# A change to a kernel

A Trainium2 kernel in raw Bass. Each change is traced through the code before it is run; then its result is given, and at the end why.

## The inputs

From the reference program:

~~~python
D_MODEL = 1024
BATCH = 1
SEQ = 1024
DEPTH = 1
CTX_LEN = 256
GRID_W = 64
MIX_WIDTH = D_MODEL
POOL_WIDTH = MIX_WIDTH // 2
POOL_GROUPS = 4
POOL_GROUP_W = POOL_WIDTH // POOL_GROUPS
POOL_WINDOWS = (2, 4, 8, 16)
GLA_WIDTH = MIX_WIDTH - POOL_WIDTH
GLA_HEADS = 4
GLA_DV = GLA_WIDTH // GLA_HEADS
GLA_DK = GLA_DV // 2
GLA_QK = GLA_HEADS * GLA_DK
GATE_RANK = 16
GATE_NORM = 16.0
CHUNK = 32
N_EXPERTS = 16
N_GROUPS = 4
EXPERTS_PER_GROUP = N_EXPERTS // N_GROUPS
TOP_K = 2
D_EXPERT = D_MODEL // 2
MOE_BLOCK = 128
N_MOD = 6
EPS = 1e-6
IN_SPLITS = (POOL_WIDTH, POOL_WIDTH + GLA_QK, POOL_WIDTH + 2 * GLA_QK,
             POOL_WIDTH + 2 * GLA_QK + GLA_WIDTH, POOL_WIDTH + 2 * GLA_QK + 2 * GLA_WIDTH)
IN_WIDTH = IN_SPLITS[-1] + 2 * GATE_RANK
kernel_name = "hybrid_pool_gla_moe_prefix_dit"
_drawn_inputs = setup_inputs
def setup_inputs(seed: int = 0) -> dict:
    key = jax.random.key(seed)
    ks = jax.random.split(key, 22)
    nrm = lambda kk, shape, scale: scale * jax.random.normal(kk, shape, jnp.float32)
    return {
        "x": nrm(ks[0], (BATCH, SEQ, D_MODEL), 1.0),
        "c": nrm(ks[1], (BATCH, D_MODEL), 1.0),
        "ctx": nrm(ks[2], (BATCH, CTX_LEN, D_MODEL), 1.0),
        "c_ctx": nrm(ks[3], (D_MODEL,), 1.0),
        "w_mod": nrm(ks[4], (DEPTH, D_MODEL, N_MOD * D_MODEL), 0.5 * D_MODEL ** -0.5),
        "b_mod": nrm(ks[5], (DEPTH, N_MOD * D_MODEL), 0.02),
        "norm1": 1.0 + nrm(ks[6], (DEPTH, D_MODEL), 0.05),
        "norm2": 1.0 + nrm(ks[7], (DEPTH, D_MODEL), 0.05),
        "w_in": nrm(ks[8], (DEPTH, D_MODEL, IN_WIDTH), D_MODEL ** -0.5),
        "w_gk2": nrm(ks[9], (DEPTH, 2, GATE_RANK, GLA_QK), GATE_RANK ** -0.5),
        "b_gk": nrm(ks[10], (DEPTH, 2, GLA_QK), 0.5),
        "w_pool": nrm(ks[11], (DEPTH, POOL_GROUPS, POOL_GROUP_W, POOL_GROUP_W), POOL_GROUP_W ** -0.5),
        "pool_scale": 1.0 + nrm(ks[12], (DEPTH, POOL_WIDTH), 0.1),
        "gla_gain": 1.0 + nrm(ks[13], (DEPTH, GLA_DV), 0.05),
        "w_out": nrm(ks[14], (DEPTH, MIX_WIDTH, D_MODEL), MIX_WIDTH ** -0.5),
        "w_router": nrm(ks[15], (D_MODEL, N_EXPERTS), D_MODEL ** -0.5),
        "router_bias": nrm(ks[16], (N_EXPERTS,), 0.01),
        "w1": nrm(ks[17], (DEPTH, N_EXPERTS, D_MODEL, D_EXPERT), D_MODEL ** -0.5),
        "w3": nrm(ks[18], (DEPTH, N_EXPERTS, D_MODEL, D_EXPERT), D_MODEL ** -0.5),
        "w2": nrm(ks[19], (DEPTH, N_EXPERTS, D_EXPERT, D_MODEL), D_EXPERT ** -0.5),
        "norm_f": 1.0 + nrm(ks[20], (D_MODEL,), 0.05),
    }
def setup_inputs(seed=0):
    import zlib
    import numpy as np
    out = dict(_drawn_inputs(seed))
    spreads = {}
    factors = {'ctx': 4.025, 'c_ctx': 4.714, 'gla_gain': 3.256}
    for name, (base, spread) in spreads.items():
        noise = np.random.default_rng([zlib.crc32(name.encode()), seed]).standard_normal(out[name].shape)
        drawn = base * np.exp(spread * noise) if base else spread * noise
        out[name] = __import__('jax').numpy.asarray(drawn.astype(out[name].dtype))
    for name, factor in factors.items():
        out[name] = (out[name] * factor).astype(out[name].dtype)
    return out
~~~

## The kernel

This version passes the check below. Parts that the changes do not touch are left out, as marked.

~~~python
from contextlib import ExitStack
import numpy as np
import concourse.bass as bass
from concourse import mybir
F32 = mybir.dt.float32
I32 = mybir.dt.int32
F32R = mybir.dt.float32r
ALU = mybir.AluOpType
ACT = mybir.ActivationFunctionType
AX = mybir.AxisListType
P = 128
D = 1024
KC = D // P
NX = 8
NCT = 2
NT = NX + NCT
# ... lines 17 to 22 left out
HALF = 512
HEADS = 4
DV = 128
DK = 64
QK = HEADS * DK
# ... lines 28 to 34 stand in the diff
MAXB = 31
NB = MAXB + 1
UNIT = KC * HALF
BIG = 1.0e30
def box_inverse_counts():
    out = np.zeros((NG, GRID_H + GRID_W), np.float32)
    for g, w in enumerate(WINDOWS):
        for base, n in ((0, GRID_H), (GRID_H, GRID_W)):
            i = np.arange(n)
            count = np.clip(i + w - w // 2, 0, n) - np.clip(i - w // 2, 0, n)
            out[g, base:base + n] = (1.0 / count).astype(np.float32)
    return out.reshape(1, -1)
def hybrid_block(nc, x, c, ctx_in, c_ctx, w_mod, b_mod, norm1, norm2, w_in, w_gk2, b_gk, w_pool,
                 pool_scale, gla_gain, w_out, w_router, router_bias, w1, w3, w2, norm_f, inv_counts, out):
    with ExitStack() as stack:
        def sb(name, shape, dt=F32):
            return stack.enter_context(nc.sbuf_tensor(name, shape, dt))
# ... lines 52 to 56 left out
        def at(off, pattern=None, n=None, **dims):
            v = arena[:, off:off + n]
            return v.rearrange(pattern, **dims) if pattern else v
        RING = 2
        LATE, SPARE = RING, RING + 1
        O_HX = RING * UNIT
        O_S = O_HX + KC * NT * P
        ring = [at(off, "p (k n) -> p k n", UNIT, k=KC) for off in (0, UNIT, O_S, O_S + UNIT)]
        state_in = at(O_S, "p (t d a n) -> p t d a n", NX * HALF, t=NX, d=2, a=2)
        hxT = at(O_HX, "p (k t) -> p k t", KC * NT * P, k=KC)
        O_F = O_S + NX * HALF
        O_Q = O_F + 4096
        qdec = at(O_Q, "p (t d a i) -> p t d a i", NX * HALF, t=NX, d=2, a=2)
        O_K = O_Q + NX * HALF
        kdec = at(O_K, "p (t d a i) -> p t d a i", NT * HALF, t=NT, d=2, a=2)
        O_V = O_K + NT * HALF
        vals = at(O_V, "p (t n) -> p t n", NT * HALF, t=NT)
        O_G = O_V + NT * HALF
# ... lines 75 to 90 stand in the diff
        mrow = at(O_G + 7 * HALF, None, HALF)[0:1]
        smask = at(O_K + NX * HALF, "p (h d n) -> p h d n", 1024, h=2, d=2)
        ssum = at(O_V + NX * HALF, "p (h n) -> p h n", HALF, h=2)
        onorm = at(O_V + NX * HALF + HALF, None, HALF)
        x2 = at(O_HX, "p (t n) -> p t n", NX * D, t=NX)
        g1b, a2b = (at(O_HX + NX * D + i * D, None, D) for i in range(2))
        s2b = at(O_F, None, D)
        hx2 = at(O_F + D, "p (s n) -> p s n", 2 * D, s=2)
        hx2T = at(O_F + 3 * D, None, D)
        cmpb = at(O_G, "p (b e) -> p b e", NB * NE, b=NB)
        onehot = at(O_G + D, "p (s n) -> p s n", 2 * NX * P, s=2 * NX)
# ... lines 102 to 126 left out
        y2 = at(O_Q + YS * D, "p (s n) -> p s n", YS * D, s=YS)
        fin = at(4 * D, "p (s n) -> p s n", 2 * D, s=2)
        sqf = at(6 * D, None, D)
        nfb = at(7 * D, None, D)
        ident = sb("ident", [P, P])
        mask = sb("mask", [P, 2, P])
        tri = sb("tri", [P, 2, P + 1])
        midc = sb("midc", [P, 2])
        small = sb("small", [P, 85])
        ktok = sb("ktok", [P, 2, 2, P])
# ... lines 137 to 143 stand in the diff
        expo = sb("expo", [P, 4])
        dec1 = sb("dec1", [P, NT, 2, 2])
        dec2 = sb("dec2", [P, NT, 2, 2])
# ... lines 147 to 153 left out
        w_rt = sb("w_rt", [P, KC, NE])
        bias_b = sb("bias_b", [P, NE])
        ps = stack.enter_context(nc.psum_tensor("ps", [P, 8, 512], F32))
        hx_dram = nc.dram_tensor("hx_rows", [NX * P, D], F32).ap()
# ... lines 158 to 164 stand in the diff
            proj_done ev_a ev_v pool_w_loaded
            kt_done kt_ready kv_done state_step state_saved s_chain
            sc_done sc_masked s_summed o_done osq_ready oss_ready opow_ready on_ready og_ready ot_done mixg_ready
# ... lines 168 to 174 left out
        S = {n: sem(n) for n in names}
        row_loaded = [sem(f"row_loaded{t}") for t in range(NT)]
        ring_loaded = [sem(f"ring_loaded{i}") for i in range(RING + 2)]
# ... lines 178 to 181 left out
        w_loaded, w_high, w_split = ([sem(f"{n}_{w}") for w in ("w1", "w3", "w2")] for n in ("w_loaded", "w_high", "w_split"))
# ... lines 183 to 186 left out
        def link(eng, chain, ins):
            name, count = chain
            count[0] += 1
            ins.then_inc(S[name], 1)
            eng.wait_ge(S[name], count[0])
# ... lines 192 to 199 left out
        def unit_src(u):
# ... lines 201 to 205 left out
            col = {"v": COL_V, "qk": COL_Q, "g": COL_G, "u": COL_U}[kind]
            return win_v[:, :, col:col + HALF]
        def unit_used(u):
            if u[0] == "mod" and u[1] < 4:
                return S["mod_used"], u[1] + 1
            if u[0] == "mod":
                return S["macc_ready"], u[1] - 3
            last = {"v": ("v", NT - 1), "qk": ("q", 1, 1), "g": ("g", NX - 1), "u": ("u", NG - 1, 1)}[u[0]]
            return S["proj_done"], group_no[last] + 1
# ... lines 215 to 226 stand in the diff
            on_act = g[0] == "g" or (g[0] == "v" and g[1] % 2 == 0) or (g[0] == "u")
            if on_act:
                na += 1
                evac[n] = ("ev_a", na)
            else:
                nv += 1
                evac[n] = ("ev_v", nv)
        group_no = {g: n for n, g in enumerate(groups)}
        def evacuated(g):
            s, v = evac[group_no[g]]
# ... lines 237 to 279 left out
        def _(sp):
            sp.dma_start(small_rows[0:8, :], c.rearrange("o (k p) -> (o k) p", p=P)).then_inc(S["small_loaded"], 16)
            sp.dma_start(small_rows[8:16, :], c_ctx.rearrange("(k p) -> k p", p=P)).then_inc(S["small_loaded"], 16)
            sp.dma_start(small_rows[16:24, :], norm1.rearrange("o (k p) -> (o k) p", p=P)).then_inc(S["small_loaded"], 16)
            sp.dma_start(small_rows[24:32, :], norm2.rearrange("o (k p) -> (o k) p", p=P)).then_inc(S["small_loaded"], 16)
# ... lines 285 to 294 stand in the diff
            def load_expert(e, turn, first=False):
                for j, w in enumerate((w1, w3, w2)):
                    n = 3 * turn + j
                    if first and n < 2:
                        sp.wait_ge(S["y_done"], 2 * (NX - 1) + j + 1)
                    elif first and n == 2:
                        sp.wait_ge(S["y_filled"], 16 * 2 * NX)
                        sp.wait_ge(S["x2_stored"], 16 * NX)
                        sp.wait_ge(S["hx2_ready"], NX)
                    elif not (first and n == 3):
                        sp.wait_ge(w_split[(j + 2) % 3], 2 * e - (2 if j == 0 else 0))
                        sp.sem_inc(S["split_seen"], 1)
                    if not (first and turn == 0):
                        sp.wait_ge(w_loaded[j], 16 * e)
# ... lines 309 to 316 left out
            for done in w_split:
                sp.wait_ge(done, 2 * NE)
            sp.dma_start(x2, x_dram.rearrange("(t p) n -> p t n", p=P)).then_inc(S["x2_back"], 16)
            for t in range(NX):
                sp.wait_ge(S["fout_ready"], t + 1)
                sp.dma_start(out[0, t * P:(t + 1) * P, :], fin[:, t % 2, :]).then_inc(stored[t % 2], 16)
            for par in range(2):
                sp.wait_ge(stored[par], 16 * NX // 2)
        @block.gpsimd
        def _(pool):
# ... lines 327 to 358 left out
            for d in range(2):
                pool.dma_start(w_gk[16 * d:16 * d + 16, d, :], w_gk2[0, d]).then_inc(S["gk_loaded"], 16)
            pool.dma_start(w_gk[32:33, :, :], b_gk).then_inc(S["gk_loaded"], 16)
            pool.dma_start(w_r[:, :, :], win_v[:, :, COL_R:COL_R + RANK2]).then_inc(S["rw_loaded"], 16)
# ... lines 363 to 376 left out
            for i in range(8):
# ... lines 378 to 380 left out
                pool.wait_ge(S["mrow_ready"], i + 1)
# ... lines 382 to 429 left out
            for t in range(NX):
                pool.wait_ge(S["fss_ready"], t + 1)
                link(pool, bc, pool.tensor_scalar(stat[:, NT + t:NT + t + 1], stat[:, t:t + 1], 1.0 / D, EPS, ALU.mult, ALU.add))
                pool.tensor_tensor(stat[:, 2 * NT + t:2 * NT + t + 1], stat[:, NT + t:NT + t + 1], expo[:, 0:1], ALU.pow)\
                    .then_inc(S["fpow_ready"], 1)
                pool.wait_ge(S["fpow_ready"], t + 1)
                if t + YS < NX:
# ... lines 437 to 469 stand in the diff
                act.wait_ge(S["proj_done"], n + 1)
            def decays(t):
                act.wait_ge(S["lg_min"], 2 * (t + 1))
                act.activation(absl[:, t % 2, :], absl[:, t % 2, :], ACT.Exp, scale=-1.0).then_inc(S["lg_exp"], 1)
                act.wait_ge(S["lg_exp"], t + 1)
                act.activation(absl[:, t % 2, :], absl[:, t % 2, :], ACT.Ln, bias=1.0).then_inc(S["lg_ln"], 1)
            def decay_exp(t):
                act.wait_ge(S["cum_done"], t + 1)
                for d in range(2):
                    cum = ps[:, 5 + d, 0:2 * (P + 1)].rearrange("p (a i) -> p a i", a=2)
                    if t < NX:
                        act.activation(qdec[:, t, d], cum[:, :, 0:P], ACT.Exp)
                    act.activation(kdec[:, t, d], cum[:, :, 0:P], ACT.Exp, scale=-1.0)
                    end = P - 1 if d == 0 else 0
# ... lines 484 to 506 stand in the diff
                    if n >= 1:
                        act.wait_ge(S["kv_done"], n)
                    act.activation(ktok[:, :, :, :].rearrange("p d a n -> p (d a n)"), ps[:, 4, :], ACT.Copy).then_inc(S["kt_ready"], 1)
                if 1 <= n <= NX:
                    m = group_no[("g", n - 1)]
# ... lines 512 to 521 stand in the diff
            def turned_out(u, h):
                act.wait_ge(S["hx2_turned"], 2 * u + h + 1)
                if h == 0 and u >= 1:
                    act.wait_ge(S["logit_done"], u)
                act.activation(hx2T[:, h * HALF:(h + 1) * HALF], ps[:, 7, :], ACT.Copy).then_inc(S["hx2T_ready"], 1)
            def mixed_pool(g):
                for h in range(2):
                    act.wait_ge(S["mixp_done"], 2 * g + h + 1)
                    act.activation(uT[:, g, h * HALF:(h + 1) * HALF], ps[:, 5 + h, :], ACT.Copy,
                                   scale=small[:, 80 + g:81 + g]).then_inc(S["mixp_ready"], 1)
            def logits_out(u):
                act.wait_ge(S["rl_turned"], u + 1)
                act.activation(logit[:, u, :], ps[:, 7, P:P + NE], ACT.Copy).then_inc(S["rl_out"], 1)
            for t in range(NX + 2):
# ... lines 536 to 545 left out
                if t < NX:
                    for h in range(2):
                        act.wait_ge(S["o_done"], t + 1)
                        act.activation(sqg[:, h, :], ps[:, 2 + h, 0:256], ACT.Square).then_inc(S["osq_ready"], 1)
# ... lines 550 to 554 left out
                if t < NX:
                    act.wait_ge(S["ot_done"], t + 1)
                    act.activation(gate[:, t, :], ps[:, 4, :], ACT.Copy, scale=small[:, 84:85]).then_inc(S["mixg_ready"], 1)
                if 1 <= t <= NX:
# ... lines 559 to 562 left out
                    act.activation(hx2[:, w % 2, :], x2[:, w, :], ACT.Square, accum_out=stat[:, w:w + 1]).then_inc(S["ss2_ready"], 1)
                    for blk in (NE + w, NE + NX + w):
                        act.dma_start(y_dram[blk * P:(blk + 1) * P, :], x2[:, w, :]).then_inc(S["y_filled"], 16)
                    act.dma_start(x_dram[w * P:(w + 1) * P, :], x2[:, w, :]).then_inc(S["x2_stored"], 16)
                if t >= 2:
                    act.wait_ge(S["logit_done"], u + 1)
                    act.activation(rlT[:, :], ps[0:NE, 7, 0:P], ACT.Copy).then_inc(S["rl_ready"], 1)
# ... lines 570 to 574 left out
            def high(j, base, k):
                act.activation(half_of(j, w_hi[j][:, :], k), half_of(j, raw[:, bass.ds(base, UNIT)], k), ACT.Copy).then_inc(w_high[j], 1)
# ... lines 577 to 582 left out
            def turn_out(b):
                act.wait_ge(S["x_turned"], b + 1)
                act.activation(xTh[:, :], ps[:, 0:2, :].rearrange("p h n -> p (h n)"), ACT.Copy).then_inc(S["xh_ready"], 1)
            def gate_up(b):
                act.wait_ge(S["l1a"], b + 1)
                act.activation(hsil, ps[:, 2, :], ACT.Silu).then_inc(S["silu_done"], 1)
# ... lines 589 to 644 left out
            for t in range(NX):
                act.wait_ge(S["fin_add"], 2 * (t + 1))
                if t >= 1:
                    act.wait_ge(S["fss_ready"], t)
# ... lines 649 to 662 stand in the diff
                dve.tensor_tensor(mod[:, 0:2, :, w], ps[:, 4, 0:32].rearrange("p (s k w) -> p s k w", s=2, w=2)[:, :, :, w],
                                  b_cols[:, 0:2, :], ALU.add).then_inc(S["mod_added"], 1)
            dve.wait_ge(S["mod_added"], 2)
            for w in range(2):
# ... lines 667 to 693 stand in the diff
                ins.then_inc(S["macc_ready"], 1)
            def late_row(i):
                dve.wait_ge(S["mrow_done"], i + 1)
                dve.wait_ge(S["bmod_loaded"], 16 * (i + 1))
                if i >= 1:
                    dve.wait_ge(S["mrow_stored"], 16 * i)
                ins = dve.tensor_tensor(mrow, ps[0:1, 7, :], bmod_row, ALU.add)
                if i in (4, 5):
                    link(dve, mc, ins)
                    dve.wait_ge(S["n2_loaded"], 16 * (i - 3))
                    ins = dve.scalar_tensor_tensor(out=mrow, in0=mrow, scalar=1.0,
                                                   in1=norm2_row, op0=ALU.add, op1=ALU.mult)
                ins.then_inc(S["mrow_ready"], 1)
            def min_and_abs(t):
                dve.wait_ge(S["lg_done"], t + 1)
                dve.tensor_scalar(minl[:, t % 2, :], ps[:, 4, :], 0.0, None, ALU.min).then_inc(S["lg_min"], 1)
# ... lines 710 to 730 stand in the diff
                    h = w // 2
                    for part in range(2):
# ... lines 733 to 735 left out
                    link(dve, sc, dve.tensor_copy(boxa[:, 8:8 + GRID_H, :], uT[:, g, :].rearrange("p (r w) -> p r w", w=GRID_W)))
                    yield
                    src, dst, L = boxa, boxb, 2
                    while L <= w:
# ... lines 740 to 742 left out
                        src, dst, L = dst, src, 2 * L
# ... lines 744 to 752 left out
                    src, dst, L = wide, wide2, 2
                    while L <= w:
                        lo, n = 8 - h, GRID_W + w - L
                        link(dve, sc, dve.tensor_tensor(dst[:, :, lo:lo + n], src[:, :, lo:lo + n],
                                                        src[:, :, lo + L // 2:lo + L // 2 + n], ALU.add))
                        src, dst, L = dst, src, 2 * L
                        yield
                    link(dve, sc, dve.tensor_tensor(
                        dst[:, :, 0:GRID_W], src[:, :, 8 - h:8 - h + GRID_W],
                        icnt[:, g, GRID_H:].unsqueeze(1).broadcast_to([P, GRID_H, GRID_W]), ALU.mult))
                    ug = uT[:, g, :].rearrange("p (r w) -> p r w", w=GRID_W)
                    dve.tensor_tensor(ug, dst[:, :, 0:GRID_W], ug, ALU.subtract).then_inc(S["pooled"], 1)
# ... lines 765 to 776 stand in the diff
                    a, gr = g[1], g[2]
# ... lines 778 to 784 stand in the diff
                        else:
                            qd = qdec[:, t0:t0 + m, d, a, :]
                            ins = dve.scalar_tensor_tensor(out=qd, in0=proj_out, scalar=DK ** -0.5, in1=qd,
                                                           op0=ALU.mult, op1=ALU.mult)
                    ins.then_inc(S["ev_v"], 1)
                    for _ in range(3):
                        next(pooling, None)
            link(dve, sc, dve.tensor_tensor(dec[:, :, :, :].rearrange("p t d a -> p (t d a)"), dec1[:, :, :, :].rearrange("p t d a -> p (t d a)"),
                                            dec2[:, :, :, :].rearrange("p t d a -> p (t d a)"), ALU.mult))
            for n, tt in enumerate(steps()):
# ... lines 795 to 821 left out
            def residual(u, h):
                cols = slice(h * HALF, (h + 1) * HALF)
                dve.wait_ge(S["y_done"], 2 * u + h + 1)
                dve.tensor_tensor(hx2[:, u % 2, cols], ps[:, 5 + h, :], g1b[:, cols], ALU.mult).then_inc(S["gated"], 1)
                dve.wait_ge(S["gated"], 2 * u + h + 1)
                dve.tensor_tensor(x2[:, u, cols], x2[:, u, cols], hx2[:, u % 2, cols], ALU.add).then_inc(S["x2_ready"], 1)
            for t in range(NX + 1):
                u = t - 1
                if t < NX:
                    dve.wait_ge(S["sc_done"], t + 1)
                    for h in range(2):
                        dve.tensor_tensor(smask[:, h].rearrange("p d (a i) -> p d a i", a=2), ps[:, h, :].rearrange("p (d a i) -> p d a i", d=2, a=2),
                                          mask[:, :, :].unsqueeze(2).broadcast_to([P, 2, 2, P]), ALU.mult).then_inc(S["sc_masked"], 1)
# ... lines 835 to 837 left out
                    dve.tensor_tensor(ssum, smask[:, :, 0, :], smask[:, :, 1, :], ALU.add).then_inc(S["s_summed"], 1)
                if t >= 1:
                    if u == 0:
                        dve.wait_ge(S["bcast_loaded"], 48)
                    dve.wait_ge(row_loaded[u], 32)
# ... lines 843 to 846 left out
                if t < NX:
                    dve.wait_ge(S["osq_ready"], 2 * t + 2)
                    dve.tensor_reduce(ost[:, 0:4], sqg.rearrange("p h (a n) -> p (h a) n", a=2), AX.X, ALU.add).then_inc(S["oss_ready"], 1)
# ... lines 850 to 853 left out
                    for h in range(2):
                        dve.tensor_tensor(on[:, :, h, :], ps[:, 2 + h, 0:256].rearrange("p (a n) -> p a n", a=2),
                                          ost[:, 8 + 2 * h:10 + 2 * h].unsqueeze(2).broadcast_to([P, 2, DV]), ALU.mult).then_inc(S["on_ready"], 1)
                    dve.wait_ge(S["on_ready"], 2 * t + 2)
                    dve.tensor_tensor(onorm, onorm, gate[:, t, :], ALU.mult).then_inc(S["og_ready"], 1)
                if t >= 1:
# ... lines 860 to 863 left out
                    dve.tensor_tensor(hx2[:, u % 2, :], hx2[:, u % 2, :], s2b, ALU.add).then_inc(S["hx2_ready"], 1)
            rc = ("r_chain", [0])
            v = lambda ins: link(dve, rc, ins)
            R = rt
# ... lines 868 to 898 left out
            v(dve.tensor_tensor(R["sel"][:, 4:, :], R["oh1"], R["oh2"], ALU.add))
# ... lines 900 to 921 left out
            first = R["base"].rearrange("p o e -> p (o e)")
# ... lines 923 to 980 left out
            def weigh(b, s, pair):
                dve.wait_ge(S["l2_done"], b + 1)
                dve.wait_ge(y_stored[s], 16 * pair + 16)
                for h in range(2):
                    cols = slice(h * HALF, (h + 1) * HALF)
                    dve.scalar_tensor_tensor(out=ysb[:, s, cols], in0=ps[:, 6 + h, :], scalar=slot_w[:, bass.ds(b, 1)],
                                             in1=g2b[:, cols], op0=ALU.mult, op1=ALU.mult).then_inc(S["y_ready"], 1)
# ... lines 988 to 1022 left out
            for t in range(NX + 1):
                if t < NX:
# ... lines 1025 to 1027 left out
                    for k, buf in enumerate((y1, y2)):
                        dve.tensor_tensor(x2[:, t, :], x2[:, t, :], buf[:, t % YS, :], ALU.add).then_inc(S["fin_add"], 1)
                        dve.wait_ge(S["fin_add"], 2 * t + k + 1)
                if t >= 1:
# ... lines 1032 to 1037 left out
                    dve.scalar_tensor_tensor(out=fin[:, u % 2, :], in0=x2[:, u, :], scalar=stat[:, 2 * NT + u:2 * NT + u + 1],
                                             in1=nfb, op0=ALU.mult, op1=ALU.mult).then_inc(S["fout_ready"], 1)
        @block.tensor
        def _(pe):
            pe.wait_ge(S["small_loaded"], 16 * 7)
            pe.wait_ge(S["consts"], 2)
# ... lines 1044 to 1097 stand in the diff
                else:
                    kind, a, gr = g
                    w = unit_ready(pe, ("u" if kind == "u" else "qk", 0))
                    col = {"q": 0, "k": QK, "u": 0}[kind] + a * P
                    t0, m = tok_groups[gr]
                    for k in range(KC):
                        ins = pe.matmul(ps[:, bank, 0:m * P], w[:, k, col:col + P], hxT[:, k, t0 * P:(t0 + m) * P],
# ... lines 1105 to 1119 stand in the diff
                    for a in range(2):
                        col = (2 * d + a) * P
                        ins = pe.matmul(ps[:, 5 + d, a * (P + 1):(a + 1) * (P + 1)], spl[:, t % 2, col:col + P], tri[:, d, :],
                                        start=True, stop=True)
# ... lines 1124 to 1145 stand in the diff
                    for a in range(2):
                        ins = pe.transpose(ps[:, 4, (2 * d + a) * P:(2 * d + a + 1) * P], kdec[:, steps()[n][d], d, a, :], ident[:, :])
                ins.then_inc(S["kt_done"], 1)
            turn_k(0)
            for n, tt in enumerate(steps()):
# ... lines 1151 to 1167 left out
            pe.wait_ge(S["ev_a"], na)
            pe.wait_ge(S["mrow_ready"], 8)
# ... lines 1170 to 1234 left out
            def turn_logits(u):
                pe.wait_ge(S["rl_ready"], u + 1)
                pe.transpose(ps[:, 7, P:P + NE], rlT[:, :], ident[0:NE, 0:NE]).then_inc(S["rl_turned"], 1)
# ... lines 1238 to 1287 left out
            with pe.Fori(0, NB // 2) as pair:
                i = pair * 2
                for s in range(2):
                    with pe.If(i + s < nb):
                        b = i + s
                        e, _ = entry(pe, b)
# ... lines 1294 to 1303 left out
                        for q, done in enumerate(("l1b", "l1c")):
                            for k in range(KC):
                                if k == 0:
                                    pe.wait_ge(w_split[1], 2 * e + (q + 1))
                                col = k * HALF + q * 256
# ... lines 1309 to 1319 left out
                        for k in range(4):
# ... lines 1321 to 1324 left out
                            for h in range(2):
                                col = k * D + h * HALF
# ... lines 1327 to 1354 left out
~~~

## The check

Each version is built for the chip and then run in the instruction-level simulator with its race detector on. The run must end, and the outputs must be finite and agree with the reference within bounds. A version can fail by a data race, a semaphore race, a deadlock, NaN or inf, wrong values, a read of memory that it has not written, or a refusal by the build. The simulator fills memory that was never written with NaN and refuses most reads of bytes that still belong to an earlier tile. The race detector takes semaphore waits and drains, with what follows from them, as order. Queue order serves between TensorE's matmuls and transposes, except in the row-tile case below; on another engine it does not order a compute instruction's write after an earlier compute instruction's read, whatever the distance. It also counts as data races, when nothing orders them, two engines on one PSUM bank and 32-partition quadrant, reads included; two matmuls from different row tiles of one tiling mode into one bank and quadrant; and two Pool instructions in which different Q7 cores both read or both write the same 16 partitions, the cores being counted from each operand's start partition. A wait on an engine's compute instruction covers its earlier compute instructions. Most reads of SBUF or PSUM bytes last written under another tensor's name are refused, padding included.

## Change 1, to the kernel above

~~~diff
--- before.py
+++ after.py
@@ -28,7 +28,8 @@
 RANK2 = 32
 GATE_NORM = 16.0
 COL_U, COL_Q, COL_V, COL_G, COL_R = 0, HALF, HALF + 2 * QK, 2 * HALF + 2 * QK, 3 * HALF + 2 * QK
-R_TOK = NT * P // 4
+LAG_L, LAG_C = 4, 6
+R_STEPS = {3: (0, 4), 7: (4, 4), 9: (8, 2)}
 MID = P // 2
 NE = 16
 NGR = 4
@@ -75,16 +76,20 @@
         gate = at(O_G, "p (t n) -> p t n", NX * HALF, t=NX)
         O_U = O_G + NX * HALF
         uT = at(O_U, "p (g t) -> p g t", NG * NX * P, g=NG)
-        rows = at(O_K, "p (s n) -> p s n", NT * D, s=NT)
+        ROWS = NT - 1
+        rows_at = [O_Q + t * D for t in range(ROWS)] + [O_F]
+        assert O_Q + ROWS * D == O_V
+        rows = [at(off, None, D) for off in rows_at]
         absl = at(O_G, "p (s n) -> p s n", 1024, s=2)
         minl = at(O_G + 1024, "p (s n) -> p s n", 1024, s=2)
         spl = at(O_G + 2048, "p (s n) -> p s n", 1024, s=2)
-        mod_rows = at(O_G, None, 4 * HALF)[0:2]
-        rT = at(O_U, None, NT * P)[0:33]
-        w_r = at(O_U + 1280, "p (k n) -> p k n", KC * RANK2, k=KC)
-        w_gk = at(O_U + 1536, "p (d n) -> p d n", 2 * QK, d=2)[0:33]
-        small_rows = at(O_U + 2048, None, P)[0:85]
-        sq0 = at(O_U + 2176, None, D)
+        mod_rows = at(O_G, None, 4 * HALF)
+        w_r = at(O_U, "p (k n) -> p k n", KC * RANK2, k=KC)
+        sq0 = at(O_U + 256, None, D)
+        small_rows = at(O_U + 1280, None, P)[0:85]
+        silu_p = at(O_U + 1408, "p (k n) -> p k n", KC * RANK2, k=KC)
+        w_gk = at(O_U + 2304, "p (d n) -> p d n", 2 * QK, d=2)[0:33]
+        rT = at(O_U + 2816, None, NT * P)[0:33]
         boxa = at(O_F, "p (r w) -> p r w", 2048, r=32)
         boxb = at(O_F + 2048, "p (r w) -> p r w", 2048, r=32)
         macc = at(O_G + 6 * HALF, None, HALF)
@@ -137,7 +142,8 @@
         sqg = ktok[:, :, :, :].rearrange("p h a n -> p h (a n)")
         rlT = sb("rlT", [NE, P])
         logit = sb("logit", [P, NX, NE])
-        silu_c = sb("silu_c", [P, KC, 2])
+        silu_c = sb("silu_c", [P, KC])
+        sel = sb("sel", [P, 2])
         mod = sb("mod", [P, 2, KC, 2])
         a1 = sb("a1", [P, KC, 2])
         stat = sb("stat", [P, 4 * NT + 8])
@@ -158,7 +164,7 @@
         x_dram = nc.dram_tensor("x_rows", [NX * P, D], F32).ap()
         y_dram = nc.dram_tensor("y_rows", [NB * P, D], F32).ap()
         m_dram = nc.dram_tensor("mod_rows_dram", [8, HALF], F32).ap()
-        names = """consts small_loaded small_turned small_ready silu_ready mod_used mod_row mod_turned mod_added mod_ready
+        names = """consts pads_ready silu_copied small_loaded small_turned small_ready silu_ready mod_used mod_row mod_turned mod_added mod_ready
             macc_ready mrow_done mrow_ready m_chain n2_loaded bmod_loaded mrow_stored bcast_loaded g2_loaded nf_loaded
             ss_ready pow_ready scaled turned hx_a hx_v
             rw_loaded gk_loaded r_done rT_ready lg_done lg_min lg_exp lg_ln sp_ready cum_done cum_read
@@ -215,12 +221,19 @@
         def unit_ready(eng, u):
             eng.wait_ge(ring_loaded[unit_slot[u]], 16 * (unit_turn[u] + 1))
             return ring[unit_slot[u]]
-        EARLY = 7
         tok_groups = [(0, 4), (4, 4), (8, 2)]
         groups = ([("v", t) for t in range(NT)] + [("u", p, g) for p in range(NG) for g in range(2)]
                   + [("k", a, g) for g in range(3) for a in range(2)] + [("q", a, g) for g in range(2) for a in range(2)]
                   + [("g", t) for t in range(NX)])
         PB = 4
+        def bank_of(n):
+            return n % 2 if n < NT else n % PB
+        def bank_before(n):
+            if n < NT:
+                return n - 2
+            return {NT: -1, NT + 1: -1}.get(n, n - PB)
+        def rows_of(n):
+            return R_STEPS.get(n, (0, 0))
         evac = {}
         na = nv = 0
         for n, g in enumerate(groups):
@@ -285,10 +298,19 @@
             sp.dma_start(small_rows[32:80, :], b_mod.rearrange("o (k p) -> (o k) p", p=P)).then_inc(S["small_loaded"], 16)
             sp.dma_start(small_rows[80:84, :], pool_scale.rearrange("o (k p) -> (o k) p", p=P)).then_inc(S["small_loaded"], 16)
             sp.dma_start(small_rows[84:85, :], gla_gain).then_inc(S["small_loaded"], 16)
+            def load_rows(t):
+                if t == NT - 1:
+                    sp.wait_ge(S["mod_used"], 4)
+                src = x[0, t * P:(t + 1) * P, :] if t < NX else ctx_in[0, (t - NX) * P:(t - NX + 1) * P, :]
+                sp.dma_start(rows[t], src).then_inc(row_loaded[t], 16)
             for n, (u, slot) in enumerate(units):
                 before = [v for v, at_slot in units[:n] if at_slot == slot]
-                if u == ("v", 0):
-                    sp.wait_ge(row_loaded[NT - 1], 16)
+                if u == ("mod", 3):
+                    load_rows(0)
+                    load_rows(1)
+                if u == ("u", 0):
+                    for t in range(2, NT):
+                        load_rows(t)
                 if before:
                     sp.wait_ge(*unit_used(before[-1]))
                 sp.dma_start(ring[slot], unit_src(u)).then_inc(ring_loaded[slot], 16)
@@ -437,33 +459,27 @@
                     gather_results(t + YS)
         @block.scalar
         def _(act):
-            def row_src(t):
-                return x[0, t * P:(t + 1) * P, :] if t < NX else ctx_in[0, (t - NX) * P:(t - NX + 1) * P, :]
             act.wait_ge(S["small_ready"], 1)
-            act.activation(silu_c[:, :, :], small[:, 0:16].rearrange("p (w k) -> p k w", w=2), ACT.Silu)\
+            act.wait_ge(S["pads_ready"], 1)
+            act.activation(silu_p[:, :, 0:2], small[:, 0:16].rearrange("p (w k) -> p k w", w=2), ACT.Silu)\
                 .then_inc(S["silu_ready"], 1)
-            act.wait_ge(ring_loaded[1], 16)
-            for t in range(NT):
-                act.dma_start(rows[:, t, :], row_src(t)).then_inc(row_loaded[t], 16)
+            act.activation(silu_c[:, :], small[:, 0:8], ACT.Silu).then_inc(S["silu_copied"], 1)
+            act.preload_act_table_set("natural_log_exp_and_others")
             def square(t):
                 act.wait_ge(row_loaded[t], 16)
-                act.activation(sq0, rows[:, t, :], ACT.Square, accum_out=stat[:, t:t + 1])\
+                act.activation(sq0, rows[t], ACT.Square, accum_out=stat[:, t:t + 1])\
                     .then_inc(S["ss_ready"], 1)
                 act.wait_ge(S["ss_ready"], t + 1)
-            for t in range(EARLY):
-                square(t)
-            for j in range(4):
+            def mod_out(j):
                 act.wait_ge(S["mod_used"], j + 1)
-                act.activation(mod_rows[:, j * HALF:(j + 1) * HALF], ps[0:2, 4 + j, :], ACT.Copy).then_inc(S["mod_row"], 1)
-            for t in range(NT):
-                if t + EARLY < NT:
-                    square(t + EARLY)
+                act.activation(mod_rows[:, j * HALF:(j + 1) * HALF], ps[:, 4 + j, :], ACT.Copy).then_inc(S["mod_row"], 1)
+            def hx_out(t):
                 if t == 0:
                     act.wait_ge(S["mod_ready"], 2)
                 which = 0 if t < NX else 1
                 act.wait_ge(S["turned"], t + 1)
                 for k in range(4, KC):
-                    ins = act.activation(hxT[:, k, t * P:(t + 1) * P], ps[:, 2 * (t % 2) + 1, (k - 4) * P:(k - 3) * P],
+                    ins = act.activation(hxT[:, k, t * P:(t + 1) * P], ps[:, 3, (k - 4) * P:(k - 3) * P],
                                          ACT.Identity, bias=mod[:, 0, k, which:which + 1], scale=a1[:, k, which:which + 1])
                 ins.then_inc(S["hx_a"], 1)
             def ev(n):
@@ -484,23 +500,30 @@
                     act.activation(dec2[:, t, d, :], cum[:, :, end], ACT.Exp)
                     ins = act.activation(dec1[:, t, d, :], cum[:, :, P], ACT.Exp)
                 ins.then_inc(S["cum_read"], 1)
-            act.preload_act_table_set("natural_log_exp_and_others")
-            decays(0)
-            for t in range(NT):
-                if t + 1 < NT:
-                    decays(t + 1)
-                if t % 2 == 0:
-                    n = group_no[("v", t)]
-                    ev(n)
-                    if t == 0:
-                        act.wait_ge(S["turned"], NT)
-                    act.activation(vals[:, t, :], ps[:, n % PB, :], ACT.Copy).then_inc(S["ev_a"], 1)
-                decay_exp(t)
-            for n, g in enumerate(groups):
-                if g[0] == "u":
-                    ev(n)
-                    act.activation(uT[:, g[1], g[2] * HALF:(g[2] + 1) * HALF], ps[:, n % PB, :], ACT.Copy)\
+            for j in range(3):
+                mod_out(j)
+            square(0)
+            square(1)
+            mod_out(3)
+            hx_out(0)
+            square(2)
+            for n in range(NT + 9):
+                if n + 1 < NT:
+                    hx_out(n + 1)
+                g = groups[n - 1]
+                if n >= 1 and g[0] == "v" and g[1] % 2 == 0:
+                    ev(n - 1)
+                    act.activation(vals[:, g[1], :], ps[:, bank_of(n - 1), :], ACT.Copy).then_inc(S["ev_a"], 1)
+                if n >= 1 and g[0] == "u":
+                    ev(n - 1)
+                    act.activation(uT[:, g[1], g[2] * HALF:(g[2] + 1) * HALF], ps[:, bank_of(n - 1), :], ACT.Copy)\
                         .then_inc(S["ev_a"], 1)
+                if n + 3 < NT:
+                    square(n + 3)
+                if 0 <= n - LAG_C - 1 < NT:
+                    decay_exp(n - LAG_C - 1)
+                if 0 <= n - LAG_L - 1 < NT:
+                    decays(n - LAG_L - 1)
             for n in range(NT + 1):
                 if n < NT:
                     act.wait_ge(S["kt_done"], n + 1)
@@ -512,10 +535,10 @@
                     ev(m)
                     if n == 1:
                         act.wait_ge(S["mrow_stored"], 16 * 8)
-                    act.activation(gate[:, n - 1, :], ps[:, m % PB, :], ACT.Silu).then_inc(S["ev_a"], 1)
+                    act.activation(gate[:, n - 1, :], ps[:, bank_of(m), :], ACT.Silu).then_inc(S["ev_a"], 1)
             act.wait_ge(S["proj_done"], len(groups))
             for t in range(NX):
-                act.dma_start(x2[:, t, :], row_src(t)).then_inc(row_loaded[t], 16)
+                act.dma_start(x2[:, t, :], x[0, t * P:(t + 1) * P, :]).then_inc(row_loaded[t], 16)
             for first, dst in ((0, g1b), (4, a2b), (2, s2b)):
                 act.dma_start(dst, m_dram[first:first + 2, :].rearrange("(o k) p -> o (k p)", o=1).partition_broadcast(P))\
                     .then_inc(S["bcast_loaded"], 16)
@@ -649,14 +672,24 @@
                 act.activation(sqf, x2[:, t, :], ACT.Square, accum_out=stat[:, t:t + 1]).then_inc(S["fss_ready"], 1)
         @block.vector
         def _(dve):
+            dve.memset(silu_p, 0.0).then_inc(S["pads_ready"], 1)
             dve.wait_ge(S["small_turned"], 1)
             dve.tensor_copy(small[:, :], ps[:, 7, 0:85]).then_inc(S["small_ready"], 1)
+            dve.wait_ge(S["consts"], 2)
+            dve.tensor_reduce(sel[:, :], ident[:, :].rearrange("p (g w) -> p w g", g=4)[:, 0:2, :], AX.X, ALU.add).then_inc(S["pads_ready"], 1)
             def scale_rows(t):
                 dve.wait_ge(S["pow_ready"], t + 1)
-                dve.tensor_scalar(rows[:, t, :], rows[:, t, :], stat[:, 2 * NT + t:2 * NT + t + 1], None, ALU.mult)\
+                dve.tensor_scalar(rows[t], rows[t], stat[:, 2 * NT + t:2 * NT + t + 1], None, ALU.mult)\
                     .then_inc(S["scaled"], 1)
-            for t in range(EARLY):
-                scale_rows(t)
+            def hx_out(t):
+                which = 0 if t < NX else 1
+                dve.wait_ge(S["turned"], t + 1)
+                for k in range(4):
+                    ins = dve.tensor_scalar(hxT[:, k, t * P:(t + 1) * P], ps[:, 2, k * P:(k + 1) * P],
+                                            a1[:, k, which:which + 1], mod[:, 0, k, which:which + 1], ALU.mult, ALU.add)
+                ins.then_inc(S["hx_v"], 1)
+            scale_rows(0)
+            scale_rows(1)
             dve.wait_ge(S["mod_turned"], 1)
             b_cols = small[:, 32:80].rearrange("p (s k) -> p s k", s=N_MOD)
             for w in range(2):
@@ -667,27 +700,18 @@
                 dve.scalar_tensor_tensor(out=a1[:, :, w], in0=mod[:, 1, :, w], scalar=1.0, in1=small[:, 16:24],
                                          op0=ALU.add, op1=ALU.mult).then_inc(S["mod_ready"], 1)
             dve.wait_ge(S["mod_ready"], 2)
-            for t in range(NT):
-                if t + EARLY < NT:
-                    scale_rows(t + EARLY)
-                which = 0 if t < NX else 1
-                dve.wait_ge(S["turned"], t + 1)
-                for k in range(4):
-                    ins = dve.tensor_scalar(hxT[:, k, t * P:(t + 1) * P], ps[:, 2 * (t % 2), k * P:(k + 1) * P],
-                                            a1[:, k, which:which + 1], mod[:, 0, k, which:which + 1], ALU.mult, ALU.add)
-                ins.then_inc(S["hx_v"], 1)
-            dve.wait_ge(S["r_done"], 1)
-            for g in range(4):
-                dve.tensor_copy(rT[0:32, g * R_TOK:(g + 1) * R_TOK], ps[RANK2 * g:RANK2 * (g + 1), 5, 0:R_TOK]).then_inc(S["rT_ready"], 1)
+            dve.wait_ge(S["silu_copied"], 1)
+            hx_out(0)
+            scale_rows(2)
             sc = ("s_chain", [0])
             mc = ("m_chain", [0])
             def late_sum(i):
                 w = unit_ready(dve, ("mod", 4 + i))
                 for k in range(KC):
                     if k == 0:
-                        ins = dve.tensor_scalar(macc, w[:, k, :], silu_c[:, k, 0:1], None, ALU.mult)
+                        ins = dve.tensor_scalar(macc, w[:, k, :], silu_c[:, k:k + 1], None, ALU.mult)
                     else:
-                        ins = dve.scalar_tensor_tensor(out=macc, in0=w[:, k, :], scalar=silu_c[:, k, 0:1],
+                        ins = dve.scalar_tensor_tensor(out=macc, in0=w[:, k, :], scalar=silu_c[:, k:k + 1],
                                                        in1=macc, op0=ALU.mult, op1=ALU.add)
                     if k < KC - 1:
                         link(dve, mc, ins)
@@ -710,21 +734,17 @@
                 dve.wait_ge(S["lg_min"], 2 * t + 1)
                 dve.scalar_tensor_tensor(out=absl[:, t % 2, :], in0=minl[:, t % 2, :], scalar=-2.0, in1=ps[:, 4, :],
                                          op0=ALU.mult, op1=ALU.add).then_inc(S["lg_min"], 1)
-            min_and_abs(0)
-            for t in range(NT):
-                if t + 1 < NT:
-                    min_and_abs(t + 1)
+            def rank_out(n):
+                first, count = rows_of(n)
+                dve.wait_ge(S["r_done"], 1 + list(R_STEPS).index(n))
+                for c in range(count):
+                    dve.tensor_copy(rT[0:32, (first + c) * P:(first + c + 1) * P], ps[RANK2 * c:RANK2 * (c + 1), 7, 0:P])\
+                        .then_inc(S["rT_ready"], 1)
+            def softplus(t):
                 dve.wait_ge(S["lg_ln"], t + 1)
                 if t >= 2:
                     dve.wait_ge(S["cum_done"], t - 1)
                 dve.tensor_tensor(spl[:, t % 2, :], absl[:, t % 2, :], minl[:, t % 2, :], ALU.subtract).then_inc(S["sp_ready"], 1)
-                if t % 2 == 1:
-                    n = group_no[("v", t)]
-                    dve.wait_ge(S["proj_done"], n + 1)
-                    dve.tensor_copy(vals[:, t, :], ps[:, n % PB, :]).then_inc(S["ev_v"], 1)
-                    if t >= 3:
-                        late_row(t // 2 - 1)
-                    late_sum(t // 2)
             def pool_steps():
                 dve.wait_ge(S["pool_w_loaded"], 64)
                 for g, w in enumerate(WINDOWS):
@@ -765,12 +785,29 @@
                     dve.wait_ge(S["pooled"], g + 1)
                     yield
             pooling = pool_steps()
-            for i in range(4, 8):
-                late_row(i)
-                if i < 7:
-                    late_sum(i + 1)
-                for _ in range(3):
-                    next(pooling, None)
+            for n in range(NT + 8):
+                if n + 1 < NT:
+                    hx_out(n + 1)
+                if n - 1 in R_STEPS:
+                    rank_out(n - 1)
+                if 1 <= n <= NT and n % 2 == 0:
+                    dve.wait_ge(S["proj_done"], n)
+                    dve.tensor_copy(vals[:, n - 1, :], ps[:, bank_of(n - 1), :]).then_inc(S["ev_v"], 1)
+                if n + 3 < NT:
+                    scale_rows(n + 3)
+                if 0 <= n - LAG_C < NT:
+                    softplus(n - LAG_C)
+                if 0 <= n - LAG_L - 1 < NT:
+                    min_and_abs(n - LAG_L - 1)
+                if n >= 3 and n % 2 == 1:
+                    i = (n - 3) // 2
+                    if i >= 1:
+                        late_row(i - 1)
+                    late_sum(i)
+                if n >= NT + 4:
+                    for _ in range(3):
+                        next(pooling, None)
+            late_row(7)
             dve.wait_ge(S["cum_read"], NT)
             for n, g in enumerate(groups):
                 if g[0] in "kq":
@@ -778,7 +815,7 @@
                     t0, m = tok_groups[gr]
                     dve.wait_ge(S["proj_done"], n + 1)
                     for d in range(2):
-                        proj_out = ps[:, n % PB, 0:m * P].rearrange("p (t i) -> p t i", i=P)
+                        proj_out = ps[:, bank_of(n), 0:m * P].rearrange("p (t i) -> p t i", i=P)
                         if g[0] == "k":
                             kd = kdec[:, t0:t0 + m, d, a, :]
                             ins = dve.tensor_tensor(kd, proj_out, kd, ALU.mult)
@@ -1044,54 +1081,59 @@
             pe.transpose(ps[:, 7, 0:85], small_rows[:, :], ident[0:85, 0:85]).then_inc(S["small_turned"], 1)
             def turn_rows(t):
                 pe.wait_ge(S["scaled"], t + 1)
-                if t >= 2:
-                    pe.wait_ge(S["hx_a"], t - 1)
-                    pe.wait_ge(S["hx_v"], t - 1)
+                if t >= 1:
+                    pe.wait_ge(S["hx_a"], t)
+                    pe.wait_ge(S["hx_v"], t)
                 for k in range(KC):
-                    ins = pe.transpose(ps[:, 2 * (t % 2) + k // 4, (k % 4) * P:(k % 4 + 1) * P],
-                                       rows[:, t, k * P:(k + 1) * P], ident[:, :])
+                    ins = pe.transpose(ps[:, 2 + k // 4, (k % 4) * P:(k % 4 + 1) * P],
+                                       rows[t][:, k * P:(k + 1) * P], ident[:, :])
                 ins.then_inc(S["turned"], 1)
             def modulation(j):
                 w = unit_ready(pe, ("mod", j))
                 if j == 3:
                     pe.wait_ge(S["small_ready"], 1)
                 for k in range(KC):
-                    ins = pe.matmul(ps[0:2, 4 + j, :], silu_c[:, k, :], w[:, k, :], start=(k == 0), stop=(k == KC - 1))
+                    g = k % 4
+                    ins = pe.matmul(ps[RANK2 * g:RANK2 * (g + 1), 4 + j, :], silu_p[:, k, :], w[:, k, :], start=(k < 4), stop=(k >= 4))
                 ins.then_inc(S["mod_used"], 1)
             def turn_mod(j):
                 pe.wait_ge(S["mod_row"], j + 1)
                 for m in range(4):
                     col = 8 * j + 2 * m
-                    ins = pe.transpose(ps[:, 4, col:col + 2], mod_rows[:, j * HALF + m * P:j * HALF + (m + 1) * P], ident[0:2, 0:2])
+                    ins = pe.matmul(ps[:, 4, col:col + 2], mod_rows[:, j * HALF + m * P:j * HALF + (m + 1) * P], sel[:, :],
+                                    start=True, stop=True)
                 if j == 3:
                     ins.then_inc(S["mod_turned"], 1)
             pe.wait_ge(S["silu_ready"], 1)
             for j in range(4):
                 modulation(j)
-            turn_rows(0)
-            turn_rows(1)
+            pe.wait_ge(S["pads_ready"], 2)
             for j in range(4):
                 turn_mod(j)
-            for t in range(2, NT):
-                turn_rows(t)
-            pe.wait_ge(S["rw_loaded"], 16)
-            pe.wait_ge(S["hx_a"], NT)
-            pe.wait_ge(S["hx_v"], NT)
-            for k in range(KC):
-                for g in range(4):
-                    ins = pe.matmul(ps[RANK2 * g:RANK2 * (g + 1), 5, 0:R_TOK], w_r[:, k, :], hxT[:, k, g * R_TOK:(g + 1) * R_TOK],
-                                    start=(k == 0), stop=(k == KC - 1))
-            ins.then_inc(S["r_done"], 1)
-            pe.wait_ge(S["gk_loaded"], 48)
-            pe.wait_ge(S["consts"], 25)
+            turn_rows(0)
+            def rank_rows(n):
+                if n == 3:
+                    pe.wait_ge(S["rw_loaded"], 16)
+                else:
+                    pe.wait_ge(S["rT_ready"], rows_of(n)[0])
+                    pe.wait_ge(S["mrow_ready"], (n - 3) // 2)
+                first, count = rows_of(n)
+                for k in range(KC):
+                    for c in range(count):
+                        ins = pe.matmul(ps[RANK2 * c:RANK2 * (c + 1), 7, 0:P], w_r[:, k, :],
+                                        hxT[:, k, (first + c) * P:(first + c + 1) * P], start=(k == 0), stop=(k == KC - 1))
+                ins.then_inc(S["r_done"], 1)
             def proj(n):
                 g = groups[n]
-                if n >= PB:
-                    s, v = evac[n - PB]
+                if bank_before(n) >= 0:
+                    s, v = evac[bank_before(n)]
                     pe.wait_ge(S[s], v)
-                bank = n % PB
+                bank = bank_of(n)
                 if g[0] in "vg":
                     w = unit_ready(pe, (g[0], 0))
+                    if g[0] == "v":
+                        pe.wait_ge(S["hx_a"], g[1] + 1)
+                        pe.wait_ge(S["hx_v"], g[1] + 1)
                     for k in range(KC):
                         ins = pe.matmul(ps[:, bank, :], hxT[:, k, g[1] * P:(g[1] + 1) * P], w[:, k, :],
                                         start=(k == 0), stop=(k == KC - 1))
@@ -1105,15 +1147,16 @@
                                         start=(k == 0), stop=(k == KC - 1))
                 ins.then_inc(S["proj_done"], 1)
             def logits(t):
-                pe.wait_ge(S["rT_ready"], (t * P + P - 1) // R_TOK + 1)
+                if t == 0:
+                    pe.wait_ge(S["gk_loaded"], 48)
+                    pe.wait_ge(S["consts"], 25)
+                pe.wait_ge(S["rT_ready"], t + 1)
                 if t >= 1:
                     pe.wait_ge(S["lg_min"], 2 * t)
                 pe.matmul(ps[:, 4, :], rT[:, t * P:(t + 1) * P], w_gk[:, :, :].rearrange("p d n -> p (d n)"),
                           start=True, stop=True).then_inc(S["lg_done"], 1)
             def cumulate(t):
                 pe.wait_ge(S["sp_ready"], t + 1)
-                if t == 0:
-                    pe.wait_ge(S["rT_ready"], 4)
                 if t >= 1:
                     pe.wait_ge(S["cum_read"], t)
                 for d in range(2):
@@ -1124,22 +1167,23 @@
                 ins.then_inc(S["cum_done"], 1)
             def late_turn(i):
                 pe.wait_ge(S["macc_ready"], i + 1)
+                if i in (0, 2, 3):
+                    pe.wait_ge(S["rT_ready"], {0: 4, 2: 8, 3: NT}[i])
                 if i >= 1:
                     pe.wait_ge(S["mrow_ready"], i)
                 pe.matmul(ps[0:1, 7, :], ones[:, 0:1], macc, start=True, stop=True).then_inc(S["mrow_done"], 1)
-            logits(0)
-            logits(1)
-            for t in range(NT):
-                proj(t)
-                cumulate(t)
-                if t + 2 < NT:
-                    logits(t + 2)
-                if t >= 2 and t % 2 == 0:
-                    late_turn(t // 2 - 1)
-            for n in range(NT, group_no[("g", 0)]):
+            for n in range(group_no[("g", 0)]):
+                if n + 1 < NT:
+                    turn_rows(n + 1)
                 proj(n)
-                if n < NT + 8 and n % 2 == 1:
-                    late_turn(4 + (n - NT) // 2)
+                if n in R_STEPS:
+                    rank_rows(n)
+                if 0 <= n - LAG_C < NT:
+                    cumulate(n - LAG_C)
+                if 0 <= n - LAG_L < NT:
+                    logits(n - LAG_L)
+                if 4 <= n < 20 and n % 2 == 0:
+                    late_turn((n - 4) // 2)
             def turn_k(n):
                 pe.wait_ge(S["ev_v"], nv)
                 for d in range(2):
~~~

### Trace

1. The hunks, in order:
- Constants: `R_TOK` goes; `LAG_L, LAG_C = 4, 6` and `R_STEPS` come.
- Arena: `rows` becomes nine 1024-column pieces from `O_Q`, plus one at `O_F`. `mod_rows` takes 128 partitions. The `O_U` region is re-laid and gains `silu_p`.
- `silu_c` shrinks to [P, 8]; `sel` [P, 2] is added. Semaphores `pads_ready` and `silu_copied` are new.
- `bank_of`, `bank_before`: v groups use banks 0 and 1, later groups n % 4.
- SP: `load_rows` before units mod 3 and u.
- ACT: new order of modulation, squares, hx_out, evacuations and decays.
- DVE: memset, `sel` reduction and one merged loop to n = 17.
- PE: modulation in four column tiles, `turn_mod` by matmul, row turns in banks 2 and 3, ranks in bank 7, merged loop to n = 27.

2. Layout. `O_V - O_Q` is 4096 + 5120 = 9216 = 9 * D, so the assert holds. From `O_U`: w_r 0–256, sq0 256–1280, small_rows 1280–1408, silu_p 1408–1664, w_gk 2304–2816, rT 2816–4096. Nothing overlaps, and rT ends exactly at the end of uT.

3. Is `silu_p` fully written before PE reads it? DVE memsets it with `pads_ready`; ACT waits for 1, writes columns 0:2 and posts `silu_ready`; PE waits for that. The second `pads_ready` increment is later on the same in-order DVE, so the wait for 1 means the memset. `silu_c[:, k]` is Silu of `small[:, 0:8]`, the w = 0 part as before, and DVE waits `silu_copied`.

4. Modulation sums. Tile g gets k = g with start and k = g + 4 with stop. The Trainium skill's PSUM page clears has_written bits per bank and quadrant, so the interleaved starts in four quadrants do not disturb each other. K is 128 throughout, so only column tiles differ. Each quadrant holds two real rows and 30 zero rows. `sel[p, w]` is 1 where p % 32 == w, because ident is split as (g w) with w of 32. The matmul with `mod_rows` as stationary thus sums the four partials into [128, 2]. `turn_mod(0)` overwrites bank 4 only after `mod_row` 1, and PE waits `pads_ready` 2 for `sel`. The values agree.

5. Rows. ACT needs rows 0 and 1 before `mod_out(3)`; SP issues them ahead of unit mod 3 without a wait. `rows[9]` at `O_F` lies in the spare ring slot (`O_S + UNIT == O_F`), guarded by `mod_used` 4. The slot list of `units` is left out, so a later tenant cannot be read. However boxa covers the same bytes while the last late sums run, before and after the change, which leaves the units of those sums no place there.

6. Do `qdec` and `kdec` overwrite rows still needed? `decay_exp(0)` runs at ACT n = 7, after `hx_out(8)` waited `turned` 9. Rows 0 to 8 are by then read by PE. ACT's own reads in `square` were waited through `ss_ready`. Row 9 is elsewhere, and boxa starts at DVE n = 14, after DVE waited `turned` 10. Closed.

7. uT over the scratch. Group 10 writes uT[0] over w_r and sq0 after `proj_done` 11; PE issued `rank_rows(9)` before `proj(10)`, and a wait covers earlier PE instructions. Groups 12 and 13 cover small_rows and silu_p, long read. Group 14 reaches w_gk after `proj_done` 15; `logits(9)` is at PE n = 13. Groups 15 to 17 cover rT after it too. Closed.

8. Banks.
- Rows: `turn_rows(t)` waits `hx_a` and `hx_v` t before rewriting 2 and 3.
- v: `proj(2)` waits evac[0], `proj(3)` evac[1].
- u: n = 10 and 11 take banks 2 and 3 with no evacuation wait, but `proj(9)` waited `hx_a` and `hx_v` 10. n = 12 and 13 wait evac[8] and evac[9], the last users of 0 and 1. n = 14 waits evac[10].
- Banks 5 and 6: `mod_out` emptied them before `turn_mod`.

9. Bank 7. `rank_rows(3)` follows `mod_row` 4. `late_turn(0)` at n = 4 waits `rT_ready` 4. `late_turn(1)` at n = 6 waits `mrow_ready` 1. `rank_rows(7)` waits `mrow_ready` 2, so row 1 is read out. `late_turn(2)` at n = 8 waits `rT_ready` 8. `rank_rows(9)` waits `mrow_ready` 3, and `late_turn(3)` waits `rT_ready` 10. Each handover has its wait. Rank columns: `proj(3)` waited `hx_a` 4, enough for tokens 0–3; `proj(7)` and `proj(9)` likewise.

10. Is there a cycle at n = 7? PE turns row 8 (scaled 9 from DVE n = 5, hx 8 from n = 6), projects, then waits `mrow_ready` 2. DVE n = 7 does `hx_out(8)`, already turned; `softplus(1)`, whose `lg_ln` 2 comes from ACT n = 6; `min_and_abs(2)`, whose `lg_done` 3 comes from PE n = 6; then `late_row(1)`, whose `mrow_done` 2 comes from PE n = 6. No cycle. At n = 4, DVE `hx_out(5)` needs row 5 turned, the first act of PE n = 4; `rank_out(3)` then frees `logits(0)` and `late_turn(0)`.

11. Later trips. `cumulate(n-6)` needs `softplus(n-6)` of the same n, which needs `decays(n-6)` of ACT n - 1, which needs `min_and_abs(n-6)` of DVE n - 1. `cum_read` n - 6 comes from `decay_exp(n-7)` at ACT n, needing only PE n - 1. `logits(8)` at n = 12 needs `rT_ready` 9, from DVE n = 10. The end: DVE n = 17 does row 6 and sum 7, PE n = 18 does `late_turn(7)`, and the trailing `late_row(7)` takes it. ACT n = 18 evacuates group 17.

12. Pool. `late_row(0)` at DVE n = 5 waits `bmod_loaded`. If that load follows all ten power steps, it needs `square(9)` at ACT n = 6. That needs row 7 turned, from `hx_out(6)` and `scale_rows(7)`, both before `late_row(0)`; `decays(0)` needs `min_and_abs(0)`, also earlier. No cycle. The place of the 25th `consts` increment and the pool's other waits are left out.

13. Same-engine write after read on DVE: `min_and_abs(t)` rewrites minl[t % 2], read by `softplus(t-2)`. It waits `lg_done` t + 1; PE issues `logits(t)` at n = t + 4 after `cumulate(t-2)`, which waited `sp_ready` t - 1. The lags 4 and 6 keep this. For spl, `softplus(t)` waits `cum_done` t - 1. macc is rewritten after `mrow_done`.

14. Row loads for t >= 2 sit before unit u in SP's queue. That would stall if a late unit precedes u and waits `macc_ready`; the list is left out, while slot 1 becomes free at `mod_used` 2. Counts: `ev_v` gets five from v1, v3 to v9 and then k and q; `ev_a` follows group order.

15. Weighing: no printed line yields a fault. The riskiest new access is `decay_exp` writing over the old rows, closed by ACT's wait for `turned` 9 in `hx_out(8)`; next is the sharing of bank 7, closed by the `rT_ready` and `mrow_ready` waits. What risk remains lies in unit order and pool code not printed, where a deadlock would be the likeliest failure. The forecast is a pass.

Verdict before the run: it passes the check (chance of passing: 80 in 100).

### Result

The version passed the check. It also gave the right result on a Trainium2 chip.

## Why change 1 passed

A near version failed with a data race:

~~~text
PsumBankConflict: PSUM bank conflict (core 0): Activation READ(ps) and the earlier PE WRITE(ps) both use PSUM bank 5, partitions 0-31, and nothing orders them: the earlier instruction is PE instruction #227 and engine Activation is only synchronized with PE instructions through #218.
Prior Instruction I-3230 :  PE Matmult wait:S[rT_ready]>=4 out=[dt.float32@ps_set+2944:[[4096, 32], [1, 128]]] in=[dt.float32@arena_set+8704:[[49152, 128], [1, 128]], dt.float32@arena_set+45056:[[49152, 128], [1, 32]]] start_tensor_calc=True stop_tensor_calc=False tile_size=(128, 32) tile_position=(0, 0) 
[cut]
~~~

From that version to this one:

~~~diff
--- before.py
+++ after.py
@@ -739,5 +739,5 @@
                 dve.wait_ge(S["r_done"], 1 + list(R_STEPS).index(n))
                 for c in range(count):
-                    dve.tensor_copy(rT[0:32, (first + c) * P:(first + c + 1) * P], ps[RANK2 * c:RANK2 * (c + 1), 5, 384:512])\
+                    dve.tensor_copy(rT[0:32, (first + c) * P:(first + c + 1) * P], ps[RANK2 * c:RANK2 * (c + 1), 7, 0:P])\
                         .then_inc(S["rT_ready"], 1)
             def softplus(t):
@@ -1117,8 +1117,9 @@
                 else:
                     pe.wait_ge(S["rT_ready"], rows_of(n)[0])
+                    pe.wait_ge(S["mrow_ready"], (n - 3) // 2)
                 first, count = rows_of(n)
                 for k in range(KC):
                     for c in range(count):
-                        ins = pe.matmul(ps[RANK2 * c:RANK2 * (c + 1), 5, 384:512], w_r[:, k, :],
+                        ins = pe.matmul(ps[RANK2 * c:RANK2 * (c + 1), 7, 0:P], w_r[:, k, :],
                                         hxT[:, k, (first + c) * P:(first + c + 1) * P], start=(k == 0), stop=(k == KC - 1))
                 ins.then_inc(S["r_done"], 1)
@@ -1167,4 +1168,6 @@
             def late_turn(i):
                 pe.wait_ge(S["macc_ready"], i + 1)
+                if i in (0, 2, 3):
+                    pe.wait_ge(S["rT_ready"], {0: 4, 2: 8, 3: NT}[i])
                 if i >= 1:
                     pe.wait_ge(S["mrow_ready"], i)
~~~

The easiest place to break is where the rank projection lands in PSUM. The near version put it in bank 5, columns 384:512. The message's `ps_set+2944` is 5 * 512 + 384, and its wait `rT_ready>=4` with `hxT` offset 8704, token 512, makes it the first matmul of `rank_rows(7)`.

The Activation read is likely `decay_exp(0)` on `ps[:, 5 + d, 0:2 * (P + 1)]`. ACT knows PE only through #218, likely the last transpose of `turn_rows(8)`, eight `proj(7)` matmuls before #227. `cum_done` covers the earlier `cumulate(0)`. No wait orders the ACT read against the rank matmul. The columns are disjoint, but the rule in the message and on the Trainium skill's PSUM page goes by bank and 32-partition quadrant.

This version uses bank 7, `7, 0:P`, which only DVE reads from the end of `mod_out(3)` until the last late row is out; ACT reads it again only in later stages. Its two PE users hand over by waits: `rank_rows` waits `mrow_ready` (n - 3) // 2, which is 2 at n = 7 and 3 at n = 9, and `late_turn` waits `rT_ready` 4, 8 and NT for i = 0, 2, 3. In that span, once `mod_out(1)` has emptied it, bank 5 keeps only the cumulated sums, ordered by `cum_done` and `cum_read`.

The trace in hindsight. The forecast was right. Step 9 decided it by tracing every handover of bank 7, and steps 8 and 11 left banks 5 and 6 to the cumulated sums.

Step 11 is false in "needing only PE n - 1". Before `decay_exp(n-7)`, ACT passes `hx_out(n+1)`, which at n = 7 waits `turned` 9 from PE's n = 7. No cycle follows, since `turn_rows(8)` precedes `cumulate(1)`.

Steps 5, 12 and 14 rested on left-out lines: the unit list and the pool code. The pass settles their doubts about deadlock and slot reuse for this version.

To carry over. When a matmul output moves into spare columns of a PSUM bank while another stage's software pipeline overlaps it, list every engine that reads or writes that bank and quadrant, and find a wait for each handover; disjoint columns do not separate them.
